# A change to a kernel

A Trainium2 kernel in raw Bass. Each change is traced through the code before it is run; then its result is given, and at the end why.

## The inputs

From the reference program:

~~~python
D_MODEL = 1024
BATCH = 1
SEQ = 256
DEPTH = 1
N_META = 16
BLOCK = 128
D_FF = 2816
EPS = 1e-6
NEG_INF = -1e30
MLA_HEADS = 8
MLA_Q_RANK = 256
MLA_KV_RANK = 128
MLA_NOPE_DIM = 64
MLA_ROPE_DIM = 32
MLA_QK_DIM = MLA_NOPE_DIM + MLA_ROPE_DIM
MLA_V_DIM = 64
ROPE_THETA = 10000.0
FOX_HEADS = 8
FOX_HEAD_DIM = 64
D_MIX = MLA_HEADS * MLA_V_DIM + FOX_HEADS * FOX_HEAD_DIM
IN_SPLITS = (MLA_Q_RANK, MLA_KV_RANK, MLA_ROPE_DIM, 3 * FOX_HEADS * FOX_HEAD_DIM, FOX_HEADS)
D_IN = sum(IN_SPLITS)
HG_HEADS = 8
HG_DK = 128
HG_DV = D_MODEL // HG_HEADS
HG_KW = HG_HEADS * HG_DK
HG_VW = HG_HEADS * HG_DV
HG_CHUNK = 32
CONV_WIDTH = D_MODEL
CONV_K = 31
IN_SIZES = (HG_KW, HG_KW, HG_VW, HG_VW, CONV_WIDTH, CONV_WIDTH, D_MODEL, D_MODEL)
IN_SPLITS_2 = tuple(int(s) for s in np.cumsum(IN_SIZES)[:-1])
N_IN = sum(IN_SIZES)
PEER_HEADS = 8
PEER_NKEYS = 128
PEER_EXPERTS = PEER_NKEYS * PEER_NKEYS
PEER_DQ = 256
PEER_TOPK = 16
PEER_BLOCK = 128
_drawn_inputs = setup_inputs
def setup_inputs(seed=0):
    out = dict(first_inputs(seed))
    for name, value in second_inputs(seed + 1).items():
        if name != "x":
            out[name + "_2"] = value
    return out
def setup_inputs(seed=0):
    import zlib
    import numpy as np
    out = dict(_drawn_inputs(seed))
    spreads = {}
    factors = {'g_ffn1': 5.328,
     'g_mix': 5.182,
     'g_cq': 8.0,
     'g_ckv': 8.0,
     'g_q_mla': 8.0,
     'g_k_mla': 8.0,
     'g_q_fox': 8.0,
     'g_k_fox': 8.0,
     'g_ffn2': 6.301,
     'ada_b_2': 3.912,
     'norm1_g_2': 8.0,
     'hg_norm_g_2': 45.881,
     'conv_b_2': 64.0,
     'conv_ln_g_2': 64.0,
     'conv_ln_b_2': 64.0,
     'norm2_g_2': 59.456,
     'final_g_2': 7.932}
    for name, (base, spread) in spreads.items():
        noise = np.random.default_rng([zlib.crc32(name.encode()), seed]).standard_normal(out[name].shape)
        drawn = base * np.exp(spread * noise) if base else spread * noise
        out[name] = jnp.asarray(drawn.astype(out[name].dtype))
    for name, factor in factors.items():
        out[name] = (out[name] * factor).astype(out[name].dtype)
    return out
~~~

## The kernel

This version passes the check below. Parts that the changes do not touch are left out, as marked.

~~~python
from contextlib import ExitStack
import numpy as np
import concourse.bass as bass
from concourse import mybir
F32 = mybir.dt.float32
F32R = mybir.dt.float32r
U32 = mybir.dt.uint32
ACT = mybir.ActivationFunctionType
ALU = mybir.AluOpType
AX_X = mybir.AxisListType.X
P = 128
D = 1024
KT = D // P
# ... lines 14 to 17 left out
TT = SEQ // P
# ... lines 19 to 30 left out
TOPK = 16
# ... lines 32 to 37 left out
ADA_W = 6 * D // ADA_Q
ARENA_SLOTS = 9
SLOTS = ARENA_SLOTS + RING
HEAD_ROWS = TT * TOPK
ROWS = HEADS * HEAD_ROWS
GROUP = 4
DIAGS = 8
FINAL_STEPS = 5
# ... lines 46 to 75 left out
def constants():
    c = np.zeros((P, N_CONSTS), np.float32)
    def put(name, a):
        at = CON[name][0]
        c[:a.shape[0], at:at + a.shape[1]] = a
    put("ident", np.eye(P, dtype=np.float32))
    for name, n in (("mean_d", D), ("mean_256", 256), ("mean_128", 128)):
# ... lines 83 to 96 left out
    for at in (NOPE, NOPE + half):
# ... lines 98 to 114 left out
    at, out = base, []
# ... lines 116 to 125 left out
    for at, turns in runs(base, n, peel):
# ... lines 127 to 132 left out
def program(nc, a, out):
    ctx = ExitStack()
    with ctx:
# ... lines 136 to 153 left out
        eps = sb("eps", [P, 1])
# ... lines 155 to 159 left out
        def place(at=None):
# ... lines 161 to 239 left out
        zi = view(TT, D)
# ... lines 241 to 270 left out
        rows = view(ARENA_SLOTS, 2 * D)
        hf = view(TT, D)
        h_tok = view(TT, D)
        y_gain = view(D)
        final_g = view(D)
        qh = y_gain.rearrange("p (a e t) -> p a e t", a=2, e=2)
        acc = arena[:, spot[0]:spot[0] + TT * D].rearrange("p (t d) -> p t d", t=TT)
# ... lines 278 to 291 left out
        dots = view(HEAD_ROWS)
        wts = view(HEAD_ROWS)
        fin = view(16)
# ... lines 295 to 429 left out
        fin_step = sem("fin_step")
        fin_act = sem("fin_act")
# ... lines 432 to 461 left out
        def _(sp):
# ... lines 463 to 491 left out
            for t in range(TT):
                sp.wait_ge(fin_step, (t + 1) * FINAL_STEPS)
# ... lines 494 to 496 left out
        def _(pool):
            pool.memset(eps[:, :], EPS).then_inc(set_up, 1)
# ... lines 499 to 528 left out
            for n in range(ROWS):
                hd, j = divmod(n, HEAD_ROWS)
                if j == 0:
                    pool.wait_ge(idx_done, hd + TT if hd else 1)
                elif hd == 0 and j == TOPK:
# ... lines 534 to 541 left out
        def _(act):
# ... lines 543 to 560 left out
            def norm(n, between=(), before=()):
# ... lines 562 to 567 left out
                act.activation(warm, eps[:, :], ACT.Sqrt)
# ... lines 569 to 577 left out
                act.activation(rstd[:, 0:w], ps[:, 0, 0:w], ACT.Sqrt, bias=eps[:, :]).then_inc(sqrt_done, 1)
# ... lines 579 to 617 left out
            for i in range(12):
# ... lines 619 to 627 left out
                if i == 8:
                    act.wait_ge(lat_mm, 1)
                    act.activation(lat_rms[:, 0, :], ps[:, 6, 0:T], ACT.Sqrt, bias=eps[:, :]).then_inc(lat_sqrt, 1)
                    act.activation(lat_rms[:, 1, :], ps[:, 7, 0:T], ACT.Sqrt, bias=eps[:, :]).then_inc(lat_sqrt, 1)
# ... lines 632 to 636 left out
            act.activation(frms[:, 0:32], ps[:, 6, 0:32], ACT.Sqrt, bias=eps[:, :]).then_inc(fstat_sqrt, 1)
            act.activation(frms[0:N_META, 32:40], ps[0:N_META, 6, 32:40], ACT.Sqrt, bias=eps[0:N_META, :]
                           ).then_inc(fstat_sqrt, 1)
            for b in range(4):
                act.wait_ge(q_raw_mm, b + 1)
                src = ps[0:QK, HEAD_BANKS[b], :].rearrange("p (a t) -> p a t", a=2)
                act.activation(qm[0:QK, 2 * b:2 * b + 2, :], src, ACT.Copy, scale=V("g_q")[0:QK])
                act.activation(qsq[0:QK, 2 * b:2 * b + 2, :], src, ACT.Square).then_inc(q_raw_ev, 1)
            for hd in range(HEADS):
                act.wait_ge(k_raw_mm, hd + 1)
                src = ps[0:NOPE, HEAD_BANKS[hd % 4], 0:T]
                act.activation(km[0:NOPE, hd, :], src, ACT.Copy, scale=V("g_k")[0:NOPE])
                act.activation(ksq[0:NOPE, hd, :], src, ACT.Square).then_inc(k_raw_ev, 1)
            act.wait_ge(mstat_mm, 1)
            act.activation(mrms[:, 0:32], ps[:, 6, 0:32], ACT.Sqrt, bias=eps[:, :]).then_inc(mstat_sqrt, 1)
            act.activation(mrms[0:N_META, 32:40], ps[0:N_META, 6, 32:40], ACT.Sqrt, bias=eps[0:N_META, :]
# ... lines 653 to 659 left out
            act.activation(logf[fr, 1, :], logf[fr, 1, :], ACT.Exp, scale=-1.0).then_inc(f_exp, 1)
            act.wait_ge(f_exp, 1)
            act.activation(logf[fr, 2, :], logf[fr, 1, :], ACT.Ln, bias=1.0).then_inc(f_ln, 1)
            units = 2 * HEADS * TT
            for n in range(units):
# ... lines 665 to 669 left out
                act.activation(probs[:, n % 4, 0:keys_n], ps[:, n % 3, 0:keys_n], ACT.Exp,
                               bias=nmx[:, n:n + 1], scale=q_scale(hd, t),
# ... lines 672 to 718 left out
            for m in range(KT):
                act.activation(pre[:, m, :], pre[:, m, :], ACT.Identity, scale=lb[:, 1, m:m + 1], bias=lb[:, 0, m:m + 1]
# ... lines 721 to 723 left out
            act.activation(key, pre, ACT.Identity, scale=-1.0, bias=1.0).then_inc(f_done, 1)
            act.wait_ge(half_used, half_number(1, BASE["z_gate"] - 1, 2))
            for t in range(TT):
                for half in range(2):
                    act.activation(zi[:, t, half * 512:(half + 1) * 512], ps[:, t * 2 + half, :], ACT.Copy
                                   ).then_inc(zi_ev, 1)
            for i in range(2 * EARLY + 2):
                gate_copy(i)
            act.wait_ge(cv_step, 1)
            act.wait_ge(diag_mm, 1)
            act.activation(sq2[:, :, :], z[:, 0], ACT.Square).then_inc(ln_act, 1)
            for i in range(2 * EARLY + 2, 2 * EARLY + 4):
                gate_copy(i)
            act.wait_ge(ln_mm, 2)
            act.activation(rstd[:, 0:SEQ], ps[:, 0, 0:SEQ], ACT.Sqrt, bias=eps[:, :]).then_inc(ln_act, 1)
            for i in range(2 * EARLY + 4, 2 * EARLY + 8):
                gate_copy(i)
            act.wait_ge(cv_step, 3)
            for m in range(KT):
                act.activation(z[:, 0, m, :], z[:, 0, m, :], ACT.Silu, scale=V("ln_g", m), bias=V("ln_b", m)
                               ).then_inc(ln_act, 1)
            act.wait_ge(ln_act, 2 + KT)
            act.activation(cv_hi[:, :, :], z[:, 0], ACT.Copy).then_inc(cv_hi_done, 1)
            for i in range(2 * EARLY + 8, 3 * KT):
                gate_copy(i)
            def late(n):
                piece = BASE["w_b"] + n // 2
                high(2, piece, piece % RING, piece // RING, n % 2)
            act.wait_ge(lev_in, 2 * len(LEVELS) - 1)
            late(0)
            late(1)
            for b in range(4):
                act.wait_ge(oh_mm, b + 1)
                flat = slice(2 * b, 2 * b + 2)
                act.activation(o_h[:, flat, :].rearrange("p h t -> p (h t)"), ps[:, b, :], ACT.Copy).then_inc(oh_ev, 1)
                act.activation(sq2[:, flat, :].rearrange("p h t -> p (h t)"), ps[:, b, :], ACT.Square).then_inc(oh_ev, 1)
            late(2)
            late(3)
            act.wait_ge(on_mm, 1)
            act.activation(o_rms, ps[:, 0, 0:2 * HEADS], ACT.Sqrt, bias=eps[:, :]).then_inc(on_act, 1)
            late(4)
            late(5)
            for m in range(KT):
                act.wait_ge(o_done, m + 1)
                act.activation(o_hi[:, m, :], o_h[:, m, :], ACT.Copy).then_inc(o_hi_done, 1)
            for n in range(6, 12):
                late(n)
            for m in range(KT):
                late(12 + m)
                act.wait_ge(merged, m + 1)
                act.activation(m_hi[:, m, :], gates[:, 1, m, :], ACT.Copy).then_inc(m_hi_done, 1)
            norm(4, before=[lambda n=n: late(n) for n in range(20, 24)])
            act.dma_start(final_g, a["final_g"].rearrange("(o d) -> o d", o=1).broadcast_to([P, D])
                          ).then_inc(final_in, 16)
            def tok_copy(n):
                act.wait_ge(tok_mm, n + 1)
                act.activation((hf, h_tok)[n // 4][:, n // 2 % 2, n % 2 * 512:n % 2 * 512 + 512], ps[:, 6 + n % 2, :], ACT.Copy
                               ).then_inc(tok_ev, 1)
            def gate_exp(hd):
                act.wait_ge(gate_sub, hd + 1)
                act.activation(own_gate, own_gate, ACT.Exp).then_inc(gate_e, 1)
            for hd in range(HEADS):
                if hd == HEADS - 2:
                    gate_exp(0)
                for e in range(2):
                    act.wait_ge(q_mm, hd * 2 + e + 1)
                    if hd >= 2:
                        act.wait_ge(sc_mm, hd - 1)
                    act.activation(qh[:, hd % 2, e, :], ps[:, hd % 2 * 2 + e, 0:SEQ], ACT.Copy).then_inc(q_ev, 1)
                if hd == 0:
                    tok_copy(0)
                    tok_copy(1)
                act.wait_ge(sc_mm, hd + 1)
                act.activation(scores[:, hd].rearrange("p t e n -> p (t e n)"), ps[:, 4 + hd % 2, :], ACT.Copy
                               ).then_inc(sc_ev, 1)
                if hd == 0:
                    tok_copy(2)
                    tok_copy(3)
            for n in range(4, 8):
                tok_copy(n)
            act.wait_ge(gain_mm, 1)
            for half in range(2):
                act.activation(y_gain[:, half * 512:half * 512 + 512], ps[:, half, :], ACT.Copy).then_inc(tok_ev, 1)
            for g in range(ROWS // GROUP):
                hd, j = divmod(g * GROUP, HEAD_ROWS)
                act.wait_ge(row_used, (g + 1) * GROUP)
                act.activation(dots[:, j:j + GROUP], dots[:, j:j + GROUP], ACT.Gelu).then_inc(gelu_done, 1)
                act.wait_ge(w_done, g + 1)
                for n in range(g * GROUP, (g + 1) * GROUP):
                    if n >= DIAGS:
                        act.wait_ge(row_summed, n - DIAGS + 1)
                    w = n % HEAD_ROWS
                    act.activation(diag[:, n % DIAGS, :], ident, ACT.Copy, scale=wts[:, w:w + 1]).then_inc(diag_made, 1)
                if j == TOPK - GROUP and hd < HEADS - 1:
                    gate_exp(hd + 1)
            for t in range(TT):
                act.wait_ge(fin_step, FINAL_STEPS * t + 3)
                act.activation(fin[:, 2 * t + 1:2 * t + 2], fin[:, 2 * t:2 * t + 1], ACT.Sqrt, bias=eps[:, :],
                               scale=1.0 / D).then_inc(fin_act, 1)
        @block.vector
        def _(dve):
            steps = {}
            def then(ins, s):
                steps[s.name] = steps.get(s.name, 0) + 1
                ins.then_inc(s, 1)
                dve.wait_ge(s, steps[s.name])
            dve.wait_ge(cols_in, 16)
            then(dve.tensor_tensor(lb[:, 0], V("lb0", 0, KT), V("lb1", 0, KT), ALU.max), lb_step)
            then(dve.tensor_tensor(lb[:, 1], V("lb0", 0, KT), lb[:, 0], ALU.subtract), lb_step)
            then(dve.tensor_tensor(lb[:, 2], V("lb1", 0, KT), lb[:, 0], ALU.subtract), lb_step)
            def norm(n, gain, shift=None, split=True):
                c = NORM_COLS[n]
                w = c.stop - c.start
                def u_low(k):
                    dve.wait_ge(u_hi_done, KT * n + k + 1)
                    dve.tensor_tensor(u_lo[:, k, 0:w], u[:, k, 0:w], u_hi_f[:, k, 0:w], ALU.subtract).then_inc(u_lo_done, 1)
                def shifted(k):
                    dve.wait_ge(u_scaled, KT * (n - 3) + k + 1)
                    dve.tensor_scalar(u[:, k, 0:w], u[:, k, 0:w], shift(k), None, ALU.add).then_inc(u_done, 1)
                dve.wait_ge(sqrt_done, n + 1)
                dve.reciprocal(rstd[:, 0:w], rstd[:, 0:w]).then_inc(rstd_done, 1)
                dve.wait_ge(rstd_done, n + 1)
                for k in range(KT):
                    ins = dve.scalar_tensor_tensor(u[:, k, 0:w], h[:, k, c], gain(k), rstd[:, 0:w], ALU.mult, ALU.mult)
                    if shift is None:
                        ins.then_inc(u_done, 1)
                        if k >= 2:
                            u_low(k - 2)
                    else:
                        ins.then_inc(u_scaled, 1)
                        if k:
                            shifted(k - 1)
                        if split and k >= 3:
                            u_low(k - 3)
                if shift is not None:
                    shifted(KT - 1)
                if split:
                    for k in range(KT - 2 if shift is None else KT - 3, KT):
                        u_low(k)
            def low(k, piece, slot):
                half = slot % 2 * 2
                dve.wait_ge(hi_done, half_number(k, piece, 1))
                dve.tensor_tensor(w_lo[:, half, :], ring[:, slot, 0:HALF], w_hi_f[:, half, :], ALU.subtract).then_inc(lo_done, 1)
            def low2(k, piece, slot):
                low(k, piece + 2, (slot + 2) % RING)
            def ada_add(kt, q):
                dve.wait_ge(ada_in[q % 2], kt * 32 + (q // 2 * 16 + 16))
                dve.wait_ge(ada_step, kt * ADA_Q + (q + 1))
                dve.scalar_tensor_tensor(ada_acc[:, q, :], ada_ring[:, q % 2, :], silu_c[:, bass.ds(kt, 1)],
                                         ada_acc[:, q, :], ALU.mult, ALU.add).then_inc(ada_step, 1)
            def ffn(k):
                base = BASE["ffn2" if k else "ffn1"]
                w = SEQ if k else T
                def body(piece, slot):
                    f = piece - (base - FT * k)
                    g = act_g[:, slot, 0:w]
                    dve.wait_ge(silu_done, f + 1)
                    dve.wait_ge(half_used, half_number(k, piece, 2))
                    dve.tensor_tensor(g, g, ps[:, 2 * slot + 1, 0:w], ALU.mult).then_inc(glu_made, 1)
                    dve.wait_ge(glu_made, f + 1)
                    dve.tensor_copy(glu_hi[:, bass.ds(piece - base, 1), 0:w].rearrange("p o t -> p (o t)"), g).then_inc(glu_high, 1)
                    dve.wait_ge(glu_high, f + 1)
                    dve.tensor_tensor(glu_lo[:, bass.ds(piece - base, 1), 0:w].rearrange("p o t -> p (o t)"), g,
                                      glu_hi_f[:, bass.ds(piece - base, 1), 0:w].rearrange("p o t -> p (o t)"), ALU.subtract
                                      ).then_inc(glu_done, 1)
                    low2(k, piece, slot)
                if k:
                    each_piece(dve, base, FT, lambda piece, slot, turn: body(piece, slot))
                    for piece in range(base + FT, base + FFN_P - 1):
                        low2(k, piece, piece % RING)
                else:
                    n = FT // (2 * RING)
                    with dve.Fori(0, n) as i:
                        for j in range(2 * RING):
                            body(i * (2 * RING) + j, j % RING)
                            if j % 2:
                                ada_add(i, j // 2)
                    for piece in range(n * 2 * RING, FFN_P):
                        if piece < FT:
                            body(piece, piece % RING)
                        elif piece < FFN_P - 1:
                            low2(k, piece, piece % RING)
# ... lines 906 to 1058 left out
            def level_in(n):
# ... lines 1060 to 1067 left out
                elif n:
# ... lines 1069 to 1188 left out
            def choose_sums(hd, tiles=both):
                passed()
                step(dve.tensor_copy(top_i[:, of(tiles)], top_u[:, of(tiles)]))
                chains = [(own_best[:, t], pos_u[:, t], cand[:, t]) for t in tiles]
                eight(chains, 0)
                without(chains, [left2[:, t] for t in tiles])
                passed()
                eight([(own_best[:, t], pos_u[:, t], left2[:, t]) for t in tiles], TOPK // 2)
                if tiles[-1] == TT - 1:
                    dve.tensor_tensor(own_gate, own_best, own_best[:, :, 0:1].broadcast_to([P, TT, TOPK]), ALU.subtract
                                      ).then_inc(gate_sub, 1)
            def choose_index(hd, tiles=both):
                ts = of(tiles)
                passed()
                step(dve.tensor_scalar(part_u[:, 0, ts], pos_u[:, ts], 4, None, ALU.logical_shift_right))
                step(dve.tensor_scalar(part_u[:, 1, ts], pos_u[:, ts], TOPK - 1, None, ALU.bitwise_and))
                passed()
                step(dve.tensor_copy(pos[:, :, ts], part_u[:, :, ts]))
                passed()
                iota = C("iota")[:, None, None, :].broadcast_to(square(tiles))
                for e in range(2):
                    step(dve.tensor_tensor(onehot[:, ts], pos[:, e, ts, :, None].broadcast_to(square(tiles)), iota, ALU.is_equal))
                    passed()
                    step(dve.tensor_tensor(onehot[:, ts], onehot[:, ts], top_i[:, ts, e, None, :].broadcast_to(square(tiles)), ALU.mult))
                    passed()
                    step(dve.reduce_sum(part_i[:, e, ts], onehot[:, ts], AX_X))
                    passed()
                step(dve.scalar_tensor_tensor(part_i[:, 0, ts], part_i[:, 0, ts], float(NKEYS), part_i[:, 1, ts], ALU.mult, ALU.add))
                passed()
                at = hd * HEAD_ROWS + tiles[0] * TOPK
                dve.tensor_copy(eidx[:, at:at + len(tiles) * TOPK], part_i[:, 0, ts].rearrange("p t k -> p (t k)")).then_inc(idx_done, 1)
            def dot(n):
                row = slot_of(n)[:, 0:D]
                dve.wait_ge(*landing(n))
                dve.tensor_tensor_reduce(row, row, hf[:, n % HEAD_ROWS // TOPK, :], 1.0, 0.0, ALU.mult, ALU.add,
                                         dots[:, n % HEAD_ROWS:n % HEAD_ROWS + 1]).then_inc(row_used, 1)
            def gate_made(hd):
                dve.wait_ge(gate_e, hd * 3 + 1)
                dve.reduce_sum(gate_s, own_gate, AX_X).then_inc(gate_e, 1)
                dve.wait_ge(gate_e, hd * 3 + 2)
                dve.reciprocal(gate_s, gate_s).then_inc(gate_e, 1)
                dve.wait_ge(gate_e, hd * 3 + 3)
                dve.tensor_tensor(gate[:, hd % 2], own_gate, gate_s[:, :, None].broadcast_to([P, TT, TOPK]), ALU.mult).then_inc(gate_done, 1)
            def weights(g):
                hd, j = divmod(g * GROUP, HEAD_ROWS)
                dve.wait_ge(gelu_done, g + 1)
                dve.wait_ge(gate_done, hd + 1)
                if hd:
                    dve.wait_ge(diag_made, (g + 1) * GROUP - HEAD_ROWS)
                dve.tensor_tensor(wts[:, j:j + GROUP], dots[:, j:j + GROUP],
                                  gate[:, hd % 2].rearrange("p t k -> p (t k)")[:, j:j + GROUP], ALU.mult).then_inc(w_done, 1)
            def finish(t):
                dve.wait_ge(row_summed, ROWS - (TT - 1 - t) * TOPK)
                summed = ps[:, Y_BANKS[t]:Y_BANKS[t] + 2, :].rearrange("p b d -> p (b d)")
                if t == 0:
                    dve.wait_ge(tok_ev, 10)
                    dve.wait_ge(final_in, 16)
                then(dve.tensor_tensor(acc[:, t, :], summed, y_gain, ALU.mult), fin_step)
                then(dve.tensor_tensor(acc[:, t, :], acc[:, t, :], h_tok[:, t, :], ALU.add), fin_step)
                then(dve.tensor_tensor_reduce(hf[:, t, :], acc[:, t, :], acc[:, t, :], 1.0, 0.0, ALU.mult, ALU.add,
                                              fin[:, 2 * t:2 * t + 1]), fin_step)
                dve.wait_ge(fin_act, t + 1)
                then(dve.reciprocal(fin[:, 8 + t:9 + t], fin[:, 2 * t + 1:2 * t + 2]), fin_step)
                then(dve.scalar_tensor_tensor(acc[:, t, :], acc[:, t, :], fin[:, 8 + t:9 + t], final_g[:, :], ALU.mult, ALU.mult),
                     fin_step)
            for t in range(TT):
                for part in (choose_halves, choose_rest, choose_sums, choose_index):
                    part(0, [t])
            dve.wait_ge(tok_ev, 4)
            parts = (choose_halves, choose_rest, choose_sums, choose_index)
            for g in range(ROWS // GROUP):
                hd, at = divmod(g, HEAD_ROWS // GROUP)
                for i in range(GROUP):
                    dot(g * GROUP + i)
                    if i == 0 and g:
                        weights(g - 1)
                if g == 0:
                    gate_made(0)
                if hd < HEADS - 1:
                    if at < len(parts):
# ... lines 1269 to 1278 stand in the diff
                if e:
                    pe.wait_ge(used, piece + 1)
                else:
                    pe.wait_ge(lo_done, piece + (1 - GAPS[k]))
            def split_tile(dst, k, piece, slot, e, w, ready=None, x=(u_hi, u_lo)):
                half = slot % 2 * 2 + e
                hi, lo, _ = w_parts(k)
                parts_ready(k, piece, e)
                for b in range(KT):
                    if ready:
                        ready(b)
                    block = slice(b * P, (b + 1) * P)
                    pe.matmul(dst, hi[:, half, block], x[0][:, b, 0:w], start=(b == 0), stop=False)
                    pe.matmul(dst, hi[:, half, block], x[1][:, b, 0:w], start=False, stop=False)
                    mm = pe.matmul(dst, lo[:, half, block], x[0][:, b, 0:w], start=False, stop=(b == KT - 1))
                mm.then_inc(half_used, 1)
            def blk(slot, b):
                return ring[:, slot, b * P:(b + 1) * P]
            LAG = 3
            def square_mean(n, k):
                w = NORM_COLS[n].stop - NORM_COLS[n].start
                src = sq if n < 3 else sq2
                pe.wait_ge(sq_done, KT * n + k + 1)
                mm = pe.matmul(ps[:, 0, 0:w], C("mean_d"), src[:, k, 0:w], start=(k == 0), stop=(k == KT - 1))
                if k == KT - 1:
                    mm.then_inc(ss_done, 1)
            def norm(n, first=0):
                for k in range(first, KT):
                    square_mean(n, k)
            def ffn(k):
                base = BASE["ffn2" if k else "ffn1"]
                w = SEQ if k else T
                def up(piece, slot, turn):
                    f = piece - (base - FT * k)
                    if not (k == 0 and isinstance(piece, int) and piece < RING):
                        pe.wait_ge(glu_done, f - (RING - 1))
                    first = isinstance(piece, int) and piece == base
                    if k and isinstance(piece, int) and piece == base + 2:
                        pe.wait_ge(ada_done, 1)
                    for e in range(2):
                        split_tile(ps[:, 2 * slot + e, 0:w], k, piece, slot, e, w,
                                   (lambda b: pe.wait_ge(u_lo_done, KT * 2 * k + b + 1)) if first and e == 0 else None)
                each_piece(pe, base, FT, up, peel=0 if k else RING)
                pe.wait_ge(glu_done, FT * (k + 1))
                def down(piece, slot, turn):
                    f = (piece - (base + FT)) * 2
                    for e in range(2):
                        half = slot % 2 * 2 + e
                        parts_ready(k, piece, e)
                        first = isinstance(f, int) and f + e == 0
                        hi = glu_hi[:, bass.ds(f + e, 1), 0:w].rearrange("p o t -> p (o t)")
                        lo = glu_lo[:, bass.ds(f + e, 1), 0:w].rearrange("p o t -> p (o t)")
                        for m in range(KT):
                            block = slice(m * P, (m + 1) * P)
                            pe.matmul(ps[:, m, 0:w], w_hi[:, half, block], hi, start=first, stop=False)
                            pe.matmul(ps[:, m, 0:w], w_hi[:, half, block], lo, start=False, stop=False)
                            mm = pe.matmul(ps[:, m, 0:w], w_lo[:, half, block], hi, start=False, stop=False)
                        mm.then_inc(half_used, 1)
                each_piece(pe, base + FT, FFN_P - FT - 1, down, peel=1)
                last = base + FFN_P - 1
                for e in range(2):
                    parts_ready(k, last, e)
                for m in range(KT):
                    block = slice(m * P, (m + 1) * P)
                    for e in range(2):
                        half = last % 2 * 2 + e
                        hi, lo = glu_hi[:, FT - 2 + e, 0:w], glu_lo[:, FT - 2 + e, 0:w]
                        pe.matmul(ps[:, m, 0:w], w_hi[:, half, block], hi, start=False, stop=False)
                        pe.matmul(ps[:, m, 0:w], w_hi[:, half, block], lo, start=False, stop=False)
                        mm = pe.matmul(ps[:, m, 0:w], w_lo[:, half, block], hi, start=False, stop=(e == 1))
                    mm.then_inc(down_done, 1)
                    if m >= LAG:
                        square_mean(2 * k + 1, m - LAG)
                pe.wait_ge(down_done, KT * (k + 1))
                pe.sem_inc(half_used, 1)
                pe.sem_inc(half_used, 1)
            def ada_sums(first, end):
                pe.wait_ge(ada_step, KT * ADA_Q + ADA_Q)
                flat = ada_acc.rearrange("p q w -> p (q w)")
                for m in range(first, end):
# ... lines 1359 to 1651 left out
            def last_product(name, first, x, ready=None):
                for m in range(KT):
# ... lines 1654 to 1656 left out
                    elif first < 2 * KT or m < 4:
# ... lines 1658 to 1728 left out
            for n in range(ROWS):
                hd, j = divmod(n, HEAD_ROWS)
                pe.wait_ge(diag_made, n + 1)
                for half in range(2):
                    mm = pe.matmul(ps[:, Y_BANKS[j // TOPK] + half, :], diag[:, n % DIAGS, :],
                                   slot_of(n)[:, D + half * 512:D + half * 512 + 512],
# ... lines 1735 to 1751 left out
def layout(x):
# ... lines 1753 to 1758 left out
    misc = np.zeros((D, P), np.float32)
# ... lines 1760 to 1800 left out
def kernel(**inputs):
# ... lines 1802 to 1807 left out
    out = nc.dram_tensor("out", (1, SEQ, D), F32, kind="ExternalOutput").ap()
# ... lines 1809 to 1811 left out
~~~

## The check

Each version is built for the chip and then run in the instruction-level simulator with its race detector on. The run must end, and the outputs must be finite and agree with the reference within bounds. A version can fail by a data race, a semaphore race, a deadlock, NaN or inf, wrong values, a read of memory that it has not written, or a refusal by the build. The simulator fills memory that was never written with NaN and refuses most reads of bytes that still belong to an earlier tile.

## Change 1, to the kernel above

~~~diff
--- before.py
+++ after.py
@@ -1269,10 +1269,11 @@
                         parts[at](hd + 1)
                     if at == len(parts):
                         gate_made(hd + 1)
+                elif at == HEAD_ROWS // GROUP - 3:
+                    finish(0)
                 elif at == HEAD_ROWS // GROUP - 1:
                     weights(g)
-                    for t in range(TT):
-                        finish(t)
+                    finish(1)
         @block.tensor
         def _(pe):
             def parts_ready(k, piece, e):
~~~

### Trace

1. The diff has one hunk, in the DVE row loop. A new arm `elif at == HEAD_ROWS // GROUP - 3: finish(0)` is added for the last head. The last arm now runs `weights(g)` and `finish(1)` instead of both finishes. It touches `acc[:, 0]`, `hf[:, 0]`, `fin`, the PSUM banks from `Y_BANKS[0]`, and the semaphores `row_summed`, `tok_ev`, `final_in`, `fin_step`, `fin_act`. The printed hunk shows no edit to ACT, PE or Pool.

2. Numbers. SEQ = 256 gives TT = 2, so `HEAD_ROWS` = 32, ROWS = 8 × 32 = 256, and a head has 32 / 4 = 8 groups. There are 64 groups. For head 7 (g = 56 to 63), `at` runs 0 to 7. The new arm fires at `at` = 5, g = 61; the old arm at `at` = 7, g = 63. For heads 0 to 6 the `if hd < HEADS - 1` branch is taken, so g = 0 and a middle trip such as g = 30 are unchanged.

3. DVE order around the new call. At g = 60: dot(240), weights(59), dots 241 to 243. At g = 61: dot(244), weights(60), dots 245 to 247, then `finish(0)`. weights(61) comes only at g = 62, after dot(248), hence behind `finish(0)`.

4. Can the first wait in `finish(0)` be met? `dve.wait_ge(row_summed, ROWS - (TT - 1 - t) * TOPK)` is 256 − 16 = 240, so rows 0 to 239 must be summed. ACT makes those diags in groups 0 to 59. Group 59 needs `row_used` ≥ 240 and `w_done` ≥ 60. weights(59) was issued at g = 60, giving `w_done` = 60, and dots up to 247 are issued. PE then needs `diag_made` ≥ 240 for row 239. Nothing here depends on a later DVE instruction, so this wait can be satisfied.

5. Do the early reads and writes collide with rows still in flight? Rows 240 to 255 have `j // TOPK` = 1, so PE accumulates them in `Y_BANKS[1]`, and the summed read takes `Y_BANKS[0]` and the next bank. The values in `Y_BANKS` are not printed. The later dots read `hf[:, 1, :]` because n % 32 // 16 = 1, whereas the finish writes `hf[:, 0, :]`. `qh` shares `y_gain`, but the gain copies follow the `qh` copies on ACT and `tok_ev` ≥ 10 covers them: eight `tok_copy` plus two halves.

6. What lies under `acc`? It starts at `spot[0]`, and the views following it are partly in left-out lines. Whether `gate`, still needed by weights(61) to weights(63), shares those bytes cannot be decided from the printed lines. In the old order the accumulator also opened while rows 240 to 255 could still be in flight on PE, but after every weights call.

7. Can the middle of `finish(0)` be met? Three `then(...)` steps bring `fin_step` from 0 to 3, each waiting on its own increment. Next is `dve.wait_ge(fin_act, t + 1)`, that is `fin_act` ≥ 1. Who increments it? Only ACT: `act.activation(fin[:, 2 * t + 1:...], ..., ACT.Sqrt, ...).then_inc(fin_act, 1)`, inside `for t in range(TT)`, which stands after the whole `for g in range(ROWS // GROUP)` loop on ACT.

8. Where is ACT at that time? For g = 60 it needs `row_used` ≥ 244 and `w_done` ≥ 61; weights(60) provides the latter, so group 60 goes through. Its `row_summed` waits, at most 243 − 8 + 1 = 236, are met by PE. For g = 61 it waits `row_used` ≥ 248: dots 244 to 247 have been issued, so the gelu runs. Then `act.wait_ge(w_done, g + 1)` asks for 62. `w_done` stands at 61, since weights(0) to weights(60) were issued, and weights(61) sits on DVE behind `finish(0)`.

9. So DVE waits for `fin_act` ≥ 1, which ACT can give only after groups 61 to 63. ACT waits for `w_done` ≥ 62, which DVE can give only after `finish(0)`. The Trainium skill describes the ScalarE and VectorE queues as strict FIFO, so neither can pass its blocked wait. PE stops at row 244 on `diag_made` ≥ 245. Pool has no increment of `fin_act` or `w_done` in the printed lines.

10. The remaining edit, `finish(1)` after `weights(g)` at g = 63, would have been served: `row_summed` ≥ 256, `fin_step` target 8, `fin_act` ≥ 2. It is not reached.

11. Weighing. The cycle is certain on every schedule. An overlap of `acc` with live scratch would be met slightly earlier, yet no printed line shows one. The forecast is that the run stops in head 7 with ACT at `w_done` and DVE at `fin_act`.

Verdict before the run: it deadlocks (chance of passing: 2 in 100).

### Result

The version deadlocked.

~~~text
DeadlockException: Deadlock detected!
simulate(): machine quiescent with 42 timeline(s) still parked — deadlock:
  core 0 I-13984: parked on SemWait { wait: SyncWait { sync_type: semaphore, id: 239, ant_name: Some("diag_made"), wait_mode: sem_ge_imm, wait_value: Some(245), wait_reg: None }, receive_overhead_ns: 29 }
  core 0 I-14033: parked on SemWait { wait: SyncWait { sync_type: semaphore, id: 96, ant_name: Some("barrier_Pool_Activation_PE_DVE_SP_gather"), wait_mode: sem_ge_imm, wait_value: Some(4), wait_reg: None }, receive_overhead_ns: 8 }
  core 0 I-325: parked on SemWait { wait: SyncWait { sync_type: semaphore, id: 243, ant_name: Some("fin_step"), wait_mode: sem_ge_imm, wait_value: Some(5), wait_reg: None }, receive_overhead_ns: 0 }
[cut]
~~~

## Trying a fix

Steps 7 to 9 found this fault: PE is parked on `diag_made` 245 and the waiter on `fin_step` 5 sees no fourth step. The rest of the message is cut. The `Sqrt` for tile 0 must precede ACT's `w_done` 62 wait, so that `finish(0)` stays early.

~~~diff
--- before.py
+++ after.py
@@ -805,8 +805,14 @@
             for half in range(2):
                 act.activation(y_gain[:, half * 512:half * 512 + 512], ps[:, half, :], ACT.Copy).then_inc(tok_ev, 1)
+            def fin_sqrt(t):
+                act.wait_ge(fin_step, FINAL_STEPS * t + 3)
+                act.activation(fin[:, 2 * t + 1:2 * t + 2], fin[:, 2 * t:2 * t + 1], ACT.Sqrt, bias=eps[:, :],
+                               scale=1.0 / D).then_inc(fin_act, 1)
             for g in range(ROWS // GROUP):
                 hd, j = divmod(g * GROUP, HEAD_ROWS)
                 act.wait_ge(row_used, (g + 1) * GROUP)
                 act.activation(dots[:, j:j + GROUP], dots[:, j:j + GROUP], ACT.Gelu).then_inc(gelu_done, 1)
+                if g == ROWS // GROUP - 3:
+                    fin_sqrt(0)
                 act.wait_ge(w_done, g + 1)
                 for n in range(g * GROUP, (g + 1) * GROUP):
@@ -817,8 +823,5 @@
                 if j == TOPK - GROUP and hd < HEADS - 1:
                     gate_exp(hd + 1)
-            for t in range(TT):
-                act.wait_ge(fin_step, FINAL_STEPS * t + 3)
-                act.activation(fin[:, 2 * t + 1:2 * t + 2], fin[:, 2 * t:2 * t + 1], ACT.Sqrt, bias=eps[:, :],
-                               scale=1.0 / D).then_inc(fin_act, 1)
+            fin_sqrt(1)
         @block.vector
         def _(dve):
~~~

At g = 61 ACT's new wait, `fin_step` ≥ 3, needs only `row_summed` ≥ 240 and DVE work issued before it, so `fin_act` reaches 1 and weights(61) follows. Tile 1 keeps its targets 8 and 2. The new risk is that `acc[:, 0]` is now written before the last three `weights` calls; a left-out view under it could hold `gate` or `dots`. Earlier-dead scratch is likelier there, so a pass is expected. Chance of passing: 85 in 100.

The patched version passed the check.

The run confirms that ACT's early `fin_sqrt(0)` breaks the cycle; it was not run on a chip. The patch cures the fault and keeps both early and late finishes, though the sums of rows 244 to 255 still wait behind `finish(0)`. The forecast's "needs only" is too narrow: `finish(0)` also waits for `tok_ev` ≥ 10 and `final_in` ≥ 16. What lies under `acc` was a guess at left-out lines.

## Why change 1 failed

The deciding rule is that two in-order queues deadlock when each waits for an increment that stands behind the other's blocked wait. It comes from the code's waits plus the strict FIFO queues that the Trainium skill ("PSUM — Partial Sum Buffer") gives for ScalarE and VectorE, so a chip would hang as well (not run). Before the change both finishes followed `weights(g)` at g = 63, so ACT could finish its groups first.

The trace in hindsight. The forecast was right, and by the true cause; steps 7 to 9 decided it. Step 4's claim that the wait can be met also leans on Pool's gathers and `landing(n)`, whose lines are left out; PE's wait for 245 shows that group 60's diags were made. Step 6 left open whether `acc` overlaps live scratch. The patched version keeps the early `finish(0)` and passed with the race detector on and the outputs within bounds, so the check shows no harm from such an overlap.

To carry over. When a block that waits on another engine is moved earlier in its queue, find where that engine issues the awaited increment, and check that every wait before it can be met without instructions now queued behind the block's own wait.
